# A change to a kernel

A Trainium2 kernel in Tile. Each change is traced through the code before it is run; then its result is given, and at the end why.

## The inputs

From the reference program:

~~~python
D_MODEL = 1024
BATCH = 1
SEQ = 512
DEPTH = 1
ATTN_HEADS = 8
HEAD_DIM = 64
ATTN_WIDTH = ATTN_HEADS * HEAD_DIM
CONV_WIDTH = D_MODEL - ATTN_WIDTH
CONV_KERNEL = 31
D_FF = 2816
FFN_KERNEL = 3
BLOCK_Q = 128
IN_WIDTH = 3 * ATTN_WIDTH + 2 * CONV_WIDTH
EPS = 1e-6
Q_BLOCK = 128
DA_HEADS = 4
DA_DIM = 64
NSA_HEADS = 8
NSA_GROUPS = 2
NSA_DIM = 64
NSA_CMP_BLOCK = 32
NSA_SEL_BLOCK = 64
NSA_TOPN = 16
NSA_WINDOW = 512
NSA_CMP_HIDDEN = 256
MEM_LEN = 256
CA_HEADS = 4
CA_DIM = 128
PEER_HEADS = 8
PEER_NKEYS = 128
PEER_EXPERTS = PEER_NKEYS * PEER_NKEYS
PEER_DKEY = 256
PEER_TOPK = 16
PEER_CHUNK = 128
DA_QK = DA_HEADS * 2 * DA_DIM
DA_V = DA_HEADS * 2 * DA_DIM
NSA_Q = NSA_HEADS * NSA_DIM
NSA_KV = 6 * NSA_GROUPS * NSA_DIM
NSA_G = NSA_HEADS * 3
IN_SIZES = (DA_QK, DA_QK, DA_V, NSA_Q, NSA_KV, NSA_G, D_MODEL, D_MODEL)
IN_TOTAL = DA_QK * 2 + DA_V + NSA_Q + NSA_KV + NSA_G + 2 * D_MODEL
_drawn_inputs = setup_inputs
def setup_inputs(seed=0):
    out = dict(first_inputs(seed))
    for name, value in second_inputs(seed + 1).items():
        if name != "x":
            out[name + "_2"] = value
    return out
def setup_inputs(seed=0):
    import zlib
    import numpy as np
    out = dict(_drawn_inputs(seed))
    spreads = {}
    factors = {'norm1_g': 4.583,
     'q_norm_g': 8.0,
     'k_norm_g': 8.0,
     'conv_dw_b': 5.653,
     'conv_ln_g': 5.972,
     'conv_ln_b': 8.0,
     'norm2_g': 4.765,
     'ffn_dw_b': 8.0,
     'norm_mix_2': 4.492,
     'diff_subln_2': 6.786,
     'nsa_cmp_pos_2': 3.713,
     'nsa_ck_w2_2': 2.725,
     'norm_cross_2': 8.0,
     'norm_mem_2': 8.0,
     'norm_ffn_2': 64.0,
     'norm_final_2': 8.061}
    for name, (base, spread) in spreads.items():
        noise = np.random.default_rng([zlib.crc32(name.encode()), seed]).standard_normal(out[name].shape)
        drawn = base * np.exp(spread * noise) if base else spread * noise
        out[name] = __import__('jax').numpy.asarray(drawn.astype(out[name].dtype))
    for name, factor in factors.items():
        out[name] = (out[name] * factor).astype(out[name].dtype)
    return out
~~~

## The kernel

This version passes the check below. Parts that the changes do not touch are left out, as marked.

~~~python
from contextlib import ExitStack
import concourse.bass as bass
import concourse.tile as tile
from concourse import mybir
from concourse.masks import make_identity
F32 = mybir.dt.float32
F32R = mybir.dt.float32r
BF16 = mybir.dt.bfloat16
I32 = mybir.dt.int32
U32 = mybir.dt.uint32
AF = mybir.ActivationFunctionType
ALU = mybir.AluOpType
AX = mybir.AxisListType
PSUM = bass.MemoryType.PSUM
DRAM = bass.MemoryType.DRAM
P = 128
S = 512
D = 1024
KB = D // P
NF = 22
EPS = 1e-6
NEG = -1.0e30
LAMBDA_INIT = 0.2
NT = 3
OFF = 3
FIRST = 8
TAPS0 = 4
TAPS = 6
ND = NT * P
NX = 64
NQ = P // NX
# ... lines 32 to 41 stand in the diff
class Stream:
    def __init__(self, nc, pool, chunks, raw_bufs, split_bufs):
        self.nc, self.pool, self.chunks = nc, pool, chunks
        self.raw_bufs, self.split_bufs = raw_bufs, split_bufs
        self.raw, self.parts = {}, {}
        self.nd = self.ns = self.ng = 0
        self.on_vector, self.all_vector = {"cw1": 2}, False
    def _load(self):
        i = self.nd
        key, ap, w = self.chunks[i]
        t = self.pool.tile([P, 1024], F32, name=f"wraw{i}", tag="wraw", bufs=self.raw_bufs)
        self.last_load = self.nc.sync.dma_start(t[:, :w], ap)
        self.raw[i] = t
        self.nd += 1
    def _split(self):
        i = self.ns
        while self.nd <= i:
            self._load()
        w = self.chunks[i][2]
        raw = self.raw.pop(i)
        hi = self.pool.tile([P, 1024], F32R, name=f"whi{i}", tag="whi", bufs=self.split_bufs)
        lo = self.pool.tile([P, 1024], F32R, name=f"wlo{i}", tag="wlo", bufs=self.split_bufs)
        self.nc.scalar.activation(hi[:, :w], raw[:, :w], AF.Copy)
        if self.all_vector or i % self.on_vector.get(self.chunks[i][0], 1) == 1:
            self.nc.vector.tensor_tensor(lo[:, :w], raw[:, :w], hi[:, :w].bitcast(F32), op=ALU.subtract)
        else:
            self.last_split = self.nc.gpsimd.tensor_tensor(lo[:, :w], raw[:, :w], hi[:, :w].bitcast(F32),
                                                           op=ALU.subtract)
        self.parts[i] = (hi, lo)
        self.ns += 1
    def ahead(self, loads, splits):
        while self.nd < min(len(self.chunks), self.ng + loads):
            self._load()
        while self.ns < min(len(self.chunks), self.ng + splits):
            self._split()
    def get(self, key):
        i = self.ng
        assert self.chunks[i][0] == key, (self.chunks[i][0], key)
        while self.ns <= i:
            self._split()
        r = self.parts.pop(i)
        self.ng += 1
        self.ahead(self.raw_bufs, self.split_bufs - 1)
        return r
class Kernel:
    def __init__(self, ctx, tc, a, out, stage=99, dbg=None):
        self.ctx, self.tc, self.nc, self.a, self.out = ctx, tc, tc.nc, a, out
        self.stage, self.dbg = stage, dbg or {}
        self.bgq = []
        self.cur_table, self.cur_users = None, []
    SETS = {AF.Exp: "natural_log_exp_and_others", AF.Ln: "natural_log_exp_and_others",
            AF.Silu: "silu_and_others", AF.Gelu: "gelu_and_others"}
    def act(self, out, in_, func, **kw):
        nc, tc = self.nc, self.tc
        name = self.SETS[func]
        if self.cur_table != name:
            with ExitStack() as after:
                for ins in self.cur_users:
                    after.enter_context(tc.issue_after(ins.ins))
                self.cur_load = nc.scalar.preload_act_table_set(name)
            self.cur_table, self.cur_users = name, []
        with tc.issue_after(self.cur_load.ins):
            self.cur_users.append(nc.scalar.activation(out, in_, func, **kw))
    def bg(self, n=1):
        while n > 0 and self.bgq:
            try:
                next(self.bgq[0])
                n -= 1
            except StopIteration:
                self.bgq.pop(0)
    def bg_all(self):
        while self.bgq:
            self.bg(1)
    def block(self, ps, hi, lo, x, kbs, start, stop):
        mm = self.nc.tensor.matmul
        sl = [slice(k * P, (k + 1) * P) for k in range(kbs)]
        for k in range(kbs):
            mm(ps, hi[:, sl[k]], x(k)[0], start=start and k == 0, stop=False)
            mm(ps, hi[:, sl[k]], x(k)[1], start=False, stop=False)
        for k in range(kbs):
# ... lines 122 to 127 left out
    def gemm(self, key, x, kbs=8, n=512, ps=None):
# ... lines 129 to 131 left out
        while done < kbs:
# ... lines 133 to 170 left out
    def run(self):
# ... lines 172 to 183 left out
        self.ws.ahead(1, 0)
        for db in range(KB):
            (nc.sync if db % 2 else nc.scalar).dma_start(self.xT[:, db, :], a["x"][db])
        self.ws.ahead(3, 1)
# ... lines 188 to 271 left out
    def mixer(self):
        tc, nc, a = self.tc, self.nc, self.a
        g1 = self.g["norm1_g"]
        with tc.tile_pool(name="mx", bufs=1) as mp, tc.tile_pool(name="mxp", bufs=1, space=PSUM) as pp:
# ... lines 276 to 349 left out
            def scaled_a(cb):
                glu[cb] = mp.tile([P, S], F32, name="ga", tag="tmp", bufs=5)
                nc.vector.tensor_tensor(glu[cb], pa.pop(cb), self.rstd, op=ALU.mult)
            def glu_b(cb):
# ... lines 354 to 362 left out
                nc.gpsimd.tensor_tensor(cpad[:, cb, 30:], glu.pop(cb), gb, op=ALU.mult)
# ... lines 364 to 418 left out
            def tail(b, sb):
                n = S - sb * P
                z = zs.pop((b, sb))
# ... lines 422 to 590 left out
    def mix2(self):
        tc, nc, a = self.tc, self.nc, self.a
        slopes = [2.0 ** -(h + 1) for h in range(8)]
        with tc.tile_pool(name="m2", bufs=1) as mp:
# ... lines 595 to 606 left out
            with tc.tile_pool(name="m2b", bufs=1) as bp, tc.tile_pool(name="m2bp", bufs=1, space=PSUM) as pp:
# ... lines 608 to 614 left out
                for nb in range(KB):
                    if nb + 1 < KB:
                        gate(nb + 1)
                    sg = [sgs.pop((nb, i)) for i in range(2)]
# ... lines 619 to 632 left out
    def attend2(self, mp, ap, pp, oa, slopes):
        tc, nc, a = self.tc, self.nc, self.a
        off = (0, 128, 384, 768)
        def scaled(key, name, tag, bufs, scale=None, dtype=F32):
# ... lines 637 to 703 left out
        def turn_a(h):
# ... lines 705 to 707 left out
            W0, W1 = Ws.pop((h, 0)), Ws.pop((h, 1))
# ... lines 709 to 715 left out
        def weigh_a(h):
            PT = PTs.pop(h)
# ... lines 718 to 729 left out
        def norm_a(h):
            o, sq = os_.pop(h)
# ... lines 732 to 803 left out
        def rows_b(i):
            Vb[i] = ap.tile([P, 4, P], F32, name=f"Vb{i}")
            to_rows(Vb[i], vts.pop(i))
# ... lines 807 to 848 left out
        def cmp_out(b):
            w = cm.pop(b)
# ... lines 851 to 863 left out
        def turn_b(b, s, i):
            W, r = Ws.pop((b, s, i)), sm.pop((b, s, i))
# ... lines 866 to 872 left out
        def weigh_b(b, i):
            PT = [PTs.pop((b, s, i)) for s in range(2)]
            av = avs[b]
            for kb in range(4):
# ... lines 877 to 881 left out
                if kb == 3 and i == 1:
                    nc.scalar.activation(obt[0][:, b, :], avs.pop(b), AF.Copy)
# ... lines 884 to 989 left out
    def cross(self):
        tc, nc, a = self.tc, self.nc, self.a
        c = 128 ** -0.5
        with tc.tile_pool(name="cx", bufs=1) as xp, tc.tile_pool(name="cxp", bufs=1, space=PSUM) as pp:
# ... lines 994 to 996 left out
                ps = self.gemm("cq", self.xg)
                if h == 0:
                    pr = pp.tile([P, S], F32, name="tr", tag="tr", bufs=2)
                    self.sums(pr, [self.ssq], self.ones)
                    self.rsq(self.rstd, pr, 1.0 / D, EPS, xp)
                q = xp.tile([P, S], F32, name="cq", tag="cq", bufs=2)
                nc.vector.tensor_tensor(q, ps, self.rstd, op=ALU.mult)
                W = xp.tile([P, 4, 256], F32, name="cW", tag="cW", bufs=2)
                m = xp.tile([P, 4], F32, name="cm", tag="cm", bufs=2)
                sm = xp.tile([P, 4], F32, name="csm", tag="csm", bufs=2)
                pss = []
                for j in range(2):
                    ps = pp.tile([P, 2, 256], F32, name="sc", tag="sc", bufs=3)
                    pss.append(ps)
                    for i in range(2):
                        qb = 2 * j + i
                        nc.tensor.matmul(ps[:, i, :], q[:, qb * P:(qb + 1) * P], self.mK[:, h, :],
                                         start=True, stop=True)
                    nc.vector.tensor_reduce(m[:, 2 * j:2 * j + 2], ps, axis=AX.X, op=ALU.max)
                nc.vector.tensor_scalar(m, m, -c, None, op0=ALU.mult)
                for qb in range(4):
                    self.act(W[:, qb, :], pss[qb // 2][:, qb % 2, :], AF.Exp, bias=m[:, qb:qb + 1],
                                         scale=c, accum_out=sm[:, qb:qb + 1])
                st[h] = W, sm
            def finish(h):
                W, r = st.pop(h)
                nc.vector.reciprocal(r, r)
                PT = xp.tile([P, 2, S], F32, name="cPT", tag="cPT", bufs=2)
                for qb in range(4):
                    nc.vector.tensor_scalar(W[:, qb, :], W[:, qb, :], r[:, qb:qb + 1], None, op0=ALU.mult)
                for j in range(2):
                    pt = pp.tile([P, 2, 2, P], F32, name="tr", tag="tr", bufs=2)
                    for i in range(2):
                        for mb in range(2):
                            nc.tensor.transpose(pt[:, mb, i, :], W[:, 2 * j + i, mb * P:(mb + 1) * P], self.ident)
                    nc.scalar.activation(PT[:, :, j * 256:(j + 1) * 256],
                                         pt.rearrange("p m i q -> p m (i q)"), AF.Copy)
                av = pp.tile([P, S], F32, name="av", tag="av", bufs=1)
                for mb in range(2):
                    nc.tensor.matmul(av, self.mV[:, mb, h * P:(h + 1) * P], PT[:, mb, :], start=(mb == 0), stop=(mb == 1))
                self.split(o[0][:, h, :], o[1][:, h, :], av)
            query(0)
            for h in range(1, 4):
                query(h)
                finish(h - 1)
            finish(3)
            for j in range(4):
                hi, lo = self.ws.get("co")
                for i in range(2):
                    nb = 2 * j + i
                    ps = self.pmm.tile([P, 512], F32, name="mm", tag="mm", bufs=2)
                    for kb in range(4):
                        sl = slice((i * 4 + kb) * P, (i * 4 + kb + 1) * P)
                        self.mm3(ps, (hi[:, sl], lo[:, sl]), (o[0][:, kb, :], o[1][:, kb, :]),
                                 start=(kb == 0), stop=(kb == 3))
                    nc.vector.tensor_tensor(self.xT[:, nb, :], ps, self.xT[:, nb, :], op=ALU.add)
                    self.norm_in(nb, self.xT[:, nb, :], self.g["norm_ffn_2"], self.xhi, self.xlo, self.ssq, xp)
    def peer(self):
        tc, nc, a = self.tc, self.nc, self.a
        dp = self.ctx.enter_context(tc.tile_pool(name="dram", bufs=1, space=DRAM))
        self.Gd = dp.tile([4 * NT, P, P, 32], F32, name="Gd")
        self.Ad = dp.tile([P, P, NU], F32, name="Ad")
        self.pieces = []
        self.last_gate = None
        self.nu, self.lag = P + NX, 6
        self.step, self.limit, self.total, self.credit = 0, 0, self.nu + P + 2 * self.lag, 0.0
        with tc.tile_pool(name="pe", bufs=1) as ep:
            self.gacc = ep.tile([P, D], F32, name="gacc")
            self.gw = ep.tile([P, P], F32, name="gw")
            self.gact = ep.tile([P, P], F32, name="gact")
            self.gidx = ep.tile([P, P], I32, name="gidx")
            self.xr = ep.tile([P, D], F32, name="xr")
            self.xact = ep.tile([P, NX], F32, name="xact")
            self.xidx = ep.tile([P, NX], I32, name="xidx")
            self.xx = ep.tile([P, D], F32, name="xx")
            self.us = [ep.tile([P, KB, NU], F32R, name=n) for n in ("ushi", "uslo")]
            self.gat = self.gathered(ep)
            with tc.tile_pool(name="pr", bufs=1) as rp, tc.tile_pool(name="prp", bufs=1, space=PSUM) as pp:
                e = self.route(ep, rp, pp)
            with tc.manual_schedule(engines={mybir.EngineType.PE}):
# ... lines 1077 to 1083 stand in the diff
        nc, a = self.nc, self.a
        lag = self.lag
        def fetch(tab, idx, k):
            t = ep.tile([P, D], F32, name="grow", tag="grow", bufs=7)
            with ExitStack() if self.ws.all_vector else self.tc.issue_after(self.ws.last_split.ins):
                nc.gpsimd.indirect_dma_start(out=t, out_offset=None, in_=tab.rearrange("a b d -> (a b) d"),
                                             in_offset=bass.IndirectOffsetOnAxis(ap=idx[:, k:k + 1], axis=0))
            return t
        def after():
            return self.tc.issue_after(self.last_gate.ins) if self.last_gate else ExitStack()
        def source(x):
            if self.xps is None:
                return
            for h in range(2):
                hs = slice(h * 512, (h + 1) * 512)
                nc.scalar.activation(self.xps[:, hs], x[:, hs], AF.Copy)
        jobs = [(self.xidx, k, self.xx, self.xact) for k in range(NX)]
        jobs += [(self.gidx, k, self.xr, self.gact) for k in range(P)]
        rows = {}
        for k in range(self.nu + lag):
            if k < self.nu:
                rows[k] = fetch(a["peer_ur_2"], *jobs[k][:2])
            if k >= lag:
                _, c, x, acc = jobs[k - lag]
                scr = ep.tile([P, D], BF16, name="gscr", tag="gscr", bufs=1)
                if k - lag in (0, NX):
                    source(x)
                x = x if self.xps is None else self.xps
                with after():
                    nc.vector.scalar_tensor_tensor(scr, rows.pop(k - lag), 1.0, x, op0=ALU.mult,
                                                   op1=ALU.mult, accum_out=acc[:, c:c + 1])
            if k == self.nu + lag - 1:
                self.act(self.gact, self.gact, AF.Gelu)
                nc.vector.tensor_tensor(self.gw, self.gw, self.gact, op=ALU.mult)
            yield
        for k in range(P + lag):
            if k < P:
                rows[k] = fetch(a["peer_v_2"], self.gidx, k)
            if k >= lag:
                with after():
                    nc.vector.scalar_tensor_tensor(self.gacc, rows.pop(k - lag), self.gw[:, k - lag:k - lag + 1],
                                                   self.gacc, op0=ALU.mult, op1=ALU.add)
            yield
    def fetch_step(self):
        next(self.gat)
        self.step += 1
    def fetch_steps(self, n):
        self.credit += n
        while self.credit >= 1.0 and self.step < min(self.limit, self.total):
            self.fetch_step()
            self.credit -= 1.0
        if self.step >= self.limit:
            self.credit = 0.0
    def route(self, ep, rp, pp):
        tc, nc, a = self.tc, self.nc, self.a
        sk = rp.tile([P, 16, P], F32, name="sk", tag="cand")
        self.xps = pp.tile([P, D], F32, name="xps")
        nc.sync.dma_start(sk, a["peer_sk"])
        iota_s = rp.tile([P, P], F32, name="iota", tag="tables")
        nc.gpsimd.iota(iota_s, pattern=[[1, P]], base=0, channel_multiplier=0, allow_small_or_imprecise_dtypes=True)
        tables = pp.tile([P, P + 16], F32, name="tables", tag="tables", bufs=1)
        iota, first = tables[:, :P], tables[:, P:]
        nc.vector.tensor_copy(iota, iota_s)
        xsum = rp.tile([P, NX], F32, name="xsum")
        nc.vector.tensor_reduce(xsum, self.ident.rearrange("p (q t) -> p t q", q=NQ), axis=AX.X, op=ALU.add)
        xblk = rp.tile([P, 2, 64], F32, name="xblk")
        nc.vector.memset(xblk, 0.0)
        tv = rp.tile([P, 4, 16, 16], F32, name="tv")
        tix = rp.tile([P, 4, 16, 16], U32, name="tix")
        mr = rp.tile([P, 256], F32, name="mr")
        def topk(v, ix, src, tmp):
            nc.vector.max(v[:, 0:8], src)
            nc.vector.max_index(ix[:, 0:8], v[:, 0:8], src)
            nc.vector.match_replace(tmp, v[:, 0:8], src, -3.0e38)
            nc.vector.max(v[:, 8:16], tmp)
            self.last_gate = nc.vector.max_index(ix[:, 8:16], v[:, 8:16], tmp)
        def query(b):
            ps = self.gemm("pq", self.xg)
            if b == 0:
                pr = pp.tile([P, S], F32, name="tr", tag="tr", bufs=1)
# ... lines 1164 to 1294 left out
        def gates(tb, p0=0, p1=4):
# ... lines 1296 to 1303 left out
            for x in range(first, end + 4, 4):
# ... lines 1305 to 1310 left out
                if k == 0:
                    self.write(len(self.pieces) - P // PIECE)
# ... lines 1313 to 1318 left out
                J, I = oh.pop(x)
# ... lines 1320 to 1322 left out
                def late(stg=stg, k=k, pg=pg, part=part):
                    nc.scalar.activation(stg[:, :, 4 * k:4 * k + 4], pg.rearrange("p c i -> p i c"), AF.Copy)
                    if k == 7:
                        for i0 in range(0, P, PIECE):
                            self.pieces.append((self.Gd[4 * (tb - 1) + part, :, i0:i0 + PIECE, :],
                                                stg[:, i0:i0 + PIECE]))
                yield GCOST
        def activate():
            while self.step < NX + self.lag:
# ... lines 1332 to 1342 left out
            for g in range(2):
                nc.tensor.matmul(pt[g * 64:(g + 1) * 64, 0, :NX], xblk[:, g], xsum, start=True, stop=True)
            ws = T[1][:, 2, :NX]
            nc.vector.tensor_tensor(ws, pt[:, 0, :NX], ws, op=ALU.mult)
            self.activated = True
            yield 1.0
        def both(main, side, every):
            for n, cost in enumerate(main, 1):
                yield cost
                if n % every == 0:
                    yield next(side, 0.0)
            yield from side
        def routing():
            self.pace = 2.2, 0.7
            yield from choose(1, 4, 4)
            self.limit = NX
            yield 7.0
            self.pace = 2.4, 1.25
            first = gates(1, NX // 32, 4)
            for _ in range(AHEAD):
                yield next(first)
            yield from both(first, early_choices(), 1)
            yield from both(late_gates(), last_choice(), 4)
            self.pace = 1.6, 2.0
            yield from gates(3)
        def early_choices():
            yield from choose(0)
            self.limit = self.total
            yield from choose(2)
        def last_choice():
            yield from activate()
            yield from choose(3)
        def late_gates():
            yield from gates(2)
            assert self.activated
            yield from gates(1, 0, NX // 32)
        e, work, credit = 0, routing(), 0.0
        self.pace = 2.2, 0.7
        with tc.manual_schedule(engines={mybir.EngineType.PE}):
            for b in range(8, 16):
                qt = query(b)
                if b >= 16 - EARLY:
                    self.stored_block(e, ep)
                    e += 1
                scores(b, qt[:, 0])
                if b == 8:
                    early = choose(1, 0, 4)
                for _ in range((1, 1, 1, 3, 1, 0, 0, 0)[b - 8]):
                    next(early)
                if b == 12:
                    self.limit = NX // 2
                self.fetch_steps(1.0)
            for _ in early:
                pass
            while work:
                self.stored_block(e, ep)
                credit += self.pace[0]
                while work and credit > 0.0:
                    cost = next(work, None)
                    if cost is None:
                        work = None
                    else:
                        credit -= cost
                e += 1
                self.fetch_steps(self.pace[1])
        return e
    def write(self, n):
        for _ in range(min(n, len(self.pieces))):
            with self.tc.issue_after(self.ws.last_load.ins):
                self.nc.sync.dma_start(*self.pieces.pop(0))
    def stored_block(self, e, ep):
        t = self.expert_block(e, ep)
        self.nc.scalar.dma_start(self.Ad[e], t)
        self.write(1)
    def combine(self, ep, e):
        tc, nc, a = self.tc, self.nc, self.a
        with tc.tile_pool(name="pv", bufs=1) as vp, tc.tile_pool(name="pvp", bufs=1, space=PSUM) as pp:
            self.ws.all_vector = True
            self.xps = None
            vh = self.cp.tile([P, 4, D], F32R, name="vh", tag="xhi")
# ... lines 1423 to 1434 stand in the diff
            def load(i):
                if i >= P:
                    return
                e = order[i]
                if i not in raw:
                    load_v(i)
                if i % GB == 0:
                    g = vp.tile([P, 4 * NT, GB, 32], F32, name="rgat", tag="rgat", bufs=2) if i else rgat
                    for b in ((slice(4 * NT - 1, 4 * NT),) if i == 0 else (slice(0, 4 * NT),)):
                        nc.sync.dma_start(g[:, b], self.Gd[b, :, e:e + GB, :].rearrange("b j i t -> j b i t"))
                    for c in range(GB):
                        gat[i + c] = g[:, :, c]
                if e < e0:
                    act[i] = vp.tile([P, NU], F32, name="ract", tag="ract", bufs=4)
                    nc.sync.dma_start(act[i], self.Ad[e])
            units = [P + P - e]
            def unit():
                units[0] -= 1
                left = self.total - self.step - self.credit
                self.fetch_steps(left / (units[0] - 6) if units[0] > 6 else left + 1.0)
            def fresh(i):
                if i < P and order[i] >= e0:
                    act[i] = self.expert_block(order[i], ep)
                    unit()
            def prep(i):
                if i >= P:
                    return
                r = raw.pop(i)
                nc.scalar.activation(vh[:, i % 4, :], r, AF.Copy)
                nc.vector.tensor_tensor(vl[:, i % 4, :], r, vh[:, i % 4, :].bitcast(F32), op=ALU.subtract)
                g = vp.tile([P, 512], F32, name="gg", tag="gg", bufs=2)[:, :ND]
                gt, x = gat.pop(i), NX // 32
                gb = g.rearrange("p (b t) -> p b t", t=32)
                nc.scalar.activation(gb[:, :x], gt[:, :x], AF.Copy)
                self.last_gate = nc.vector.tensor_tensor(gb[:, x:], gt[:, x:],
                                                         act.pop(i).rearrange("p (b t) -> p b t", t=32), op=ALU.mult)
                hi = vp.tile([P, ND], F32R, name="gahi", tag="gahi", bufs=4)
                lo = vp.tile([P, ND], F32R, name="galo", tag="galo", bufs=4)
                self.split(hi, lo, g)
                ga[i] = hi, lo
            mm = nc.tensor.matmul
            def add(i, tb, halves=(0, 1)):
                ts = slice(tb * P, (tb + 1) * P)
                hi, lo = ga[i]
                for h in halves:
                    ds = slice(h * 512, (h + 1) * 512)
                    for x, v in ((hi, vh), (hi, vl), (lo, vh)):
                        mm(acc[tb][h], x[:, ts], v[:, i % 4, ds], start=False,
                           stop=(i == P - 1 and x is lo), skip_group_check=True)
            rgat, i0 = vp.tile([P, 4 * NT, GB, 32], F32, name="rgat", tag="rgat", bufs=2), order[0]
            nc.sync.dma_start(rgat[:, :-1], self.Gd[:4 * NT - 1, :, i0:i0 + GB, :].rearrange("b j i t -> j b i t"))
            if e < e0:
                self.stored_block(e, ep)
                e += 1
            for tb in range(NT):
                for db in range(KB):
                    h, c = divmod(db, 4)
# ... lines 1492 to 1510 stand in the diff
            for i in range(P):
                load(i + 5)
                fresh(i + FLEAD)
                prep(i + LEAD)
                if i < P - LAST:
                    for tb in range(NT):
                        add(i, tb)
                unit()
            for tb in range(NT):
                for h in range(2):
                    for i in range(P - LAST, P):
                        add(i, tb, (h,))
            ng = ep.tile([P, D], F32, name="ng", tag="grow", bufs=7)
            nc.gpsimd.dma_start(ng, a["norm_final_2"].to_broadcast([P, D]))
            ss = vp.tile([P, 4, 2], F32, name="fss")
            rs = vp.tile([P, 4], F32, name="frs")
            rt = vp.tile([P, 2, 4], F32, name="frt")
            for tb, src in enumerate([[self.gacc[:, :512], self.gacc[:, 512:]]] + acc):
                for h in range(2):
                    sq = vp.tile([P, 512], F32, name="fsq", tag="gg", bufs=2)
                    nc.scalar.activation(sq, src[h], AF.Square, accum_out=ss[:, tb, h:h + 1])
                c = slice(tb, tb + 1)
                s, r, y, t = ss[:, tb, 0:1], rs[:, c], rt[:, 0, c], rt[:, 1, c]
                nc.vector.tensor_tensor(s, s, ss[:, tb, 1:2], op=ALU.add)
                self.act(y, s, AF.Ln, bias=self.eps_t, scale=1.0 / D)
                self.act(y, y, AF.Exp, scale=-0.5)
                nc.vector.scalar_tensor_tensor(t, s, EPS * D, y, op0=ALU.add, op1=ALU.mult)
                nc.vector.scalar_tensor_tensor(t, t, -0.5 / D, y, op0=ALU.mult, op1=ALU.mult)
                nc.vector.scalar_tensor_tensor(r, t, 1.5, y, op0=ALU.add, op1=ALU.mult)
                o = ep.tile([P, D], F32, name="o", tag="grow", bufs=7)
                for h in range(2):
                    ds = slice(h * 512, (h + 1) * 512)
                    nc.vector.scalar_tensor_tensor(o[:, ds], src[h], r, ng[:, ds], op0=ALU.mult, op1=ALU.mult)
                    (nc.sync if h else nc.scalar).dma_start(self.out[tb * P:(tb + 1) * P, ds], o[:, ds])
def blocks(w, nb=None):
    K, N = w.shape
    kb = K // 128
    return w.reshape(kb, 128, N // 128, 128).transpose(2, 1, 0, 3).reshape(N // 128, 128, kb * 128)
def cols(v):
    return v.reshape(-1, 128).T
def layout(i):
    import numpy as np
    o = {}
    o["x"] = i["x"][0].T.reshape(8, 128, 512)
    w = blocks(i["w_in"][0])
    q, k, v, ga, gb = ([n + b for b in range(4)] for n in (0, 4, 8, 12, 16))
    order = [ga[0], gb[0], q[0], k[0], ga[1], gb[1], v[0], q[1], k[1], ga[2], gb[2], q[2], k[2], v[1],
             ga[3], q[3], k[3], gb[3], v[2], v[3]]
    o["w_in"] = w[order]
    w = i["w_out"][0]
    o["w_out"] = np.concatenate([blocks(w[:512]), blocks(w[512:])]).reshape(8, 2, 128, 512).transpose(0, 2, 1, 3)
    o["w_out"] = o["w_out"].reshape(8, 128, 1024)
    w = blocks(i["w_up"][0])
    o["w_up"] = w[[j * 22 + b for b in range(22) for j in range(2)]]
    o["w_down"] = blocks(i["w_down"][0])
    for n in ("norm1_g", "norm2_g", "norm_mix_2", "norm_cross_2", "norm_mem_2", "norm_ffn_2"):
        o[n] = cols(i[n][0])
    o["conv_dw_w"] = i["conv_dw_w"][0].reshape(31, 4, 128).transpose(2, 1, 0)
    o["conv_dw_b"] = cols(i["conv_dw_b"][0])
    o["conv_ln_g"] = cols(i["conv_ln_g"][0])
    o["conv_ln_b"] = cols(i["conv_ln_b"][0])
    o["q_norm_g"] = i["q_norm_g"][0].reshape(64, 1)
    o["k_norm_g"] = i["k_norm_g"][0].reshape(64, 1)
    o["ffn_dw_w"] = i["ffn_dw_w"][0].reshape(3, 22, 128).transpose(2, 1, 0)
    o["ffn_dw_b"] = cols(i["ffn_dw_b"][0])
    w2 = i["w_in_2"][0]
    qa, ka, va, qb, kvb, gb, ga, gg = np.split(w2, np.cumsum([512, 512, 512, 512, 768, 24, 1024]), axis=1)
    o["w_va"] = blocks(va)
    o["w_qka"] = np.stack([blocks(qa), blocks(ka)], 1).reshape(8, 128, 1024)
    o["w_kvb"] = blocks(kvb)
    o["w_gb"] = gb.reshape(8, 128, 24).transpose(1, 0, 2).reshape(128, 192)
    o["w_qb"] = blocks(qb.reshape(1024, 2, 4, 64).transpose(0, 2, 1, 3).reshape(1024, 512))
    o["w_gate"] = np.stack([blocks(ga), blocks(gg)], 1).reshape(16, 128, 1024)
    wb = i["w_branch_b_2"][0].reshape(2, 4, 64, 1024).transpose(1, 0, 2, 3).reshape(512, 1024)
    o["w_branch"] = np.concatenate([blocks(i["w_branch_a_2"][0]), blocks(wb)], axis=2)
    o["w_out_2"] = blocks(i["w_out_2"][0])
    o["w_cross_q_2"] = blocks(i["w_cross_q_2"][0])
    kv = i["w_cross_kv_2"][0]
    o["w_ck"] = blocks(kv[:, :512])
    o["w_cv"] = kv[:, 512:].reshape(4, 2, 128, 512).transpose(0, 2, 1, 3).reshape(4, 128, 1024)
# ... lines 1591 to 1621 left out
~~~

## The check

Each version is built for the chip and then run in the instruction-level simulator with its race detector on. The run must end, and the outputs must be finite and agree with the reference within bounds. A version can fail by a data race, a semaphore race, a deadlock, NaN or inf, wrong values, a read of memory that it has not written, or a refusal by the build. The simulator fills memory that was never written with NaN and refuses most reads of bytes that still belong to an earlier tile. Tile gives a tile its slot at its first write; tiles of one tag take their slots in the order in which the code first writes them, while other ready work may be reordered; a deadlock over slots is found when the kernel is built. The race detector takes semaphore waits and drains, with what follows from them, as order. Queue order serves between TensorE's matmuls and transposes, except in the row-tile case below; on another engine it does not order a compute instruction's write after an earlier compute instruction's read, whatever the distance. It also counts as data races, when nothing orders them, two engines on one PSUM bank and 32-partition quadrant, reads included; two matmuls from different row tiles of one tiling mode into one bank and quadrant; and two Pool instructions in which different Q7 cores both read or both write the same 16 partitions, the cores being counted from each operand's start partition. A wait on an engine's compute instruction covers its earlier compute instructions. Most reads of SBUF or PSUM bytes last written under another tensor's name are refused, padding included.

## Change 1, to the kernel above

~~~diff
--- before.py
+++ after.py
@@ -32,10 +32,9 @@
 NU = ND - NX
 EARLY = 8
 GB = 8
-SBLK = 8
 PIECE = 64
 LEAD = 2
-FLEAD = 4
+FLEAD = 7
 LAST = 3
 GCOST = 0.85
 AHEAD = 3
@@ -1077,7 +1076,7 @@
                 self.combine(ep, e)
     def expert_block(self, e, pool):
         ps = self.gemm("u", lambda kb: (self.us[0][:, kb, :], self.us[1][:, kb, :]), n=NU)
-        t = pool.tile([P, NU], F32, name="act", tag="act", bufs=4)
+        t = pool.tile([P, NU], F32, name="act", tag="act", bufs=FLEAD)
         self.act(t, ps[:, :NU], AF.Gelu)
         return t
     def gathered(self, ep):
@@ -1423,12 +1422,8 @@
             vl = self.cp.tile([P, 4, D], F32R, name="vl", tag="xlo")
             acc = [[pp.tile([P, 512], F32, name=f"acc{tb}{h}") for h in range(2)] for tb in range(NT)]
             raw, act, gat, ga = {}, {}, {}, {}
-            e0 = min(P, e + max(len(self.pieces), SBLK))
-            old, new = list(range(0, e0 // GB * GB, GB)), list(range(e0 // GB * GB, P, GB))
-            order, no, nn = [], len(old), len(new)
-            while old or new:
-                o = (new if new and (not old or (2 * len(new) - 1) * no >= 2 * len(old) * nn) else old).pop(0)
-                order += range(o, o + GB)
+            e0 = -(-(e + len(self.pieces)) // GB) * GB
+            order = list(range(e0, P)) + list(range(e0))
             def load_v(i):
                 raw[i] = vraw[:, i % 4, :]
                 nc.sync.dma_start(raw[i], a["peer_v_2"][order[i]])
@@ -1492,19 +1487,20 @@
                     mm(acc[tb][h][:, c * P:(c + 1) * P], self.xT[:, db, (tb + 1) * P:(tb + 2) * P], self.ident,
                        start=(c == 0), stop=True, skip_group_check=True)
             vraw = self.cp.tile([P, 4, D], F32, name="vraw", tag="xT")
+            self.write(len(self.pieces))
             for i in range(4):
                 load_v(i)
             for i in range(4):
                 load(i)
-            for i in range(FLEAD):
-                fresh(i)
-            ahead = list(range(LEAD))
             while e < e0:
-                if ahead and e0 - e <= len(ahead):
-                    prep(ahead.pop(0))
                 self.stored_block(e, ep)
                 e += 1
                 unit()
+            ahead = list(range(LEAD))
+            for i in range(FLEAD):
+                if FLEAD - i <= len(ahead):
+                    prep(ahead.pop(0))
+                fresh(i)
             for i in ahead:
                 prep(i)
             load(4)
~~~

### Trace

1. The diff, hunk by hunk.
 - Constants: `SBLK` goes and `FLEAD` becomes 7.
 - `expert_block`: tag "act" in pool "pe" goes from 4 to 7 slots of [P, 320] F32.
 - `combine`: `e0` is rounded up to a multiple of `GB`. `order` becomes e0..127, then 0..e0-1. This changes the indices into `peer_v_2`, `Gd` and `Ad`.
 - Start of `combine`: `self.write(len(self.pieces))` is added before `load_v`. The stored blocks now precede all `fresh` calls, and `prep(0)`, `prep(1)` move in among the `fresh` calls.

2. Can `order` break a group? `load` fetches `self.Gd[b, :, e:e + GB, :]` when `i % GB == 0`. With e0 = 8m, 128 - e0 is also a multiple of 8, so both runs start on group boundaries. For e0 = 96, i = 0, 8, 16, 24 give e = 96, 104, 112, 120; i = 32 gives e = 0; i = 120 gives e = 88. Each `gat[i + c]` holds expert `order[i + c]`. The old `min(P, ...)` is gone, so e0 above 128 would need e + len(pieces) > 128. The final e depends on omitted `choose` costs. The main visible costs are three sets of gates, about 27 each, at paces 2.4 and 1.6, after eight early blocks. These alone leave e far below 120, but the total cannot be formed.

3. Does the "u" stream still match the expert numbers? `gemm("u", ...)` takes the next chunk whatever e is. After route, the first stored block takes chunk e, the `while e < e0` loop takes chunks up to e0-1, and `fresh(0)` takes e0 because `order[0]` = e0. `fresh` then climbs through e0+1 up to 127, and `if i < P and order[i] >= e0` stops it at i = 128 - e0. The sequence is increasing with no gap. Had `fresh` stayed ahead of the while loop, chunk e would have been used for expert e0; the moved loop closes that. The chunk list itself is in omitted lines, but the old version also consumed in increasing order: its order began with stored group 0, so its first four `fresh` calls did nothing.

4. Are the first `Gd` bytes written before `rgat` reads them? `rgat[:, :-1]` reads parts 0..10 at columns e0..e0+7, now most likely in the second half-piece (i0 = 64) rather than the first. Gates run as tb 1 parts 2,3; tb 2; tb 1 parts 0,1; tb 3. The last part is therefore 4*2+3 = 11, and pieces leave by `pop(0)`. Part 11 takes eight yields of 0.85 at pace 1.6, about four stored blocks, each calling `self.write(1)`. Part 10 contributes two pieces, and `write(len(self.pieces) - P // PIECE)` at k == 0 bounds what is older. Part 10 is thus drained before `combine`, even if its `late` ran one yield later. Only part 11 can remain, and `:-1` excludes it.

5. Is part 11 written before `load(0)` reads it? `load(0)` reads `slice(4 * NT - 1, 4 * NT)` at e0..e0+7. `self.write(len(self.pieces))` now comes before `load_v` and `load`, so both halves are in `Gd` in program order, and Tile orders the DRAM read after the write with a semaphore. `issue_after(self.ws.last_load.ins)` names an earlier instruction on the same sync engine, so the edge points backward. Later `self.write(1)` calls find an empty list and `min(n, 0)` is 0. Closed.

6. Do seven "act" slots suffice for the new lead? Stored blocks free their slots when the store to `Ad` ends. Then i = 0..4 fill five slots. At i = 5, 7-5 = 2 <= 2, so `prep(0)` runs before `fresh(5)`; at i = 6, 1 <= 1, so `prep(1)` runs before `fresh(6)`. Live afterwards: 2..6, five tiles. In the main loop i = 0 makes `fresh(7)` before `prep(2)`: live 2..7, six tiles. At i = 10: live 12..17, again six. Near the end of the fresh run the number shrinks. Seven covers it.

7. Can a cycle close through in-order PE? `fresh(i+7)` stands before `add(i)` on PE. Its "mm" bank (2 bufs) needs the Gelu of `fresh(i+5)`, whose slot needs `prep(i-2)`, whose "gahi" slot needs `add(i-6)`. That is already earlier on PE. At the start, `fresh(6)` needs a slot left by stored blocks or by nothing; `prep(0)` and `prep(1)` need only the first two of four "gahi" slots. No backward edge.

8. The other rings. `vraw[:, i % 4]`: `load(4)` overwrites slot 0 after `prep(0)`; `load(5)` overwrites slot 1 after `prep(1)`; in general `load(i+5)` follows `prep(i+1)`. "ract" with 4 slots: stored reads start at i = 128 - e0, and `load(i+5)` before `prep(i+2)` keeps i+2..i+5, four tiles. "rgat" with 2: `load(16)` comes at i = 11, when `prep(12)` has passed group 0. For e >= e0 no `ract` is allocated, and `act[i]` comes from `fresh`, at least four iterations before `prep`. The last `prep` is 127, and four "gahi" slots hold the trailing three experts.

9. Is `Ad[e]` written for every e < e0? Blocks 0..e-1 are stored in route, and e..e0-1 by the two places in `combine`. All stand before the main loop reads any, when i+5 reaches 128 - e0. If that distance were below 5, the early `load` would come before the while loop and could read `Ad[order[i]]` for small stored experts, already written. Closed.

10. Do the gathers still finish? `units` starts at 2P - e. The calls are one per while trip, one per fresh block and P in the main loop, matching it up to the uncounted first stored block. Below seven units left, `left + 1.0` exhausts `total`, so `gacc` is complete. `last_gate` always names an earlier VectorE instruction.

11. Does summing in another order alter the result? Seeds use `start=(c == 0)` and all adds use `start=False`, so the bits stay set in each bank. `stop` is tied to i == P-1. Only fp32 rounding order changes. PSUM stays at six acc banks plus two "mm".

12. Space. The growth is 3*1280 = 3840 bytes. Pool "pe" is now gacc, xr, xx 12288; gw, gact, gidx 1536; xact, xidx 512; us 20480; grow 28672; gscr 2048; act 8960: 74496 bytes. "pv" has rgat 24576, ract 5120, gg 4096, gahi and galo 12288, small tiles 96 (each padded to 32): 46176. Together 120672. xT, xhi and xlo add 49152, giving 169824 of about 212992. The stream rings (4096 per raw, 8192 per split pair), the other constants and the rest of the route pool are in omitted lines. The total cannot be formed; a refusal for space stays possible.

13. Weighing. The order, the stream, the slot counts and the DRAM writes all close. The riskiest new access is the `rgat` and `load(0)` read of `Gd` at e0..e0+7; `self.write(len(self.pieces))` closes the last part and the FIFO draining in route closes the others. What is left is 3840 bytes against an unseen total, and an e0 above 128, which the visible paces make unlikely. The forecast is a pass, with a space refusal as the main alternative.

Verdict before the run: it passes the check (chance of passing: 73 in 100).

### Result

The version passed the check. It also gave the right result on a Trainium2 chip.

## Why change 1 passed

A near version produced NaN or inf:

~~~text
NonfiniteError: Gd_8835 has 32768 nan elements, 100%
~~~

From that version to this one:

~~~diff
--- before.py
+++ after.py
@@ -1488,4 +1488,5 @@
                        start=(c == 0), stop=True, skip_group_check=True)
             vraw = self.cp.tile([P, 4, D], F32, name="vraw", tag="xT")
+            self.write(len(self.pieces))
             for i in range(4):
                 load_v(i)
~~~

The most fragile place is the first gate load. With `order = list(range(e0, P)) + list(range(e0))`, `load(0)` reads part 11, `slice(4 * NT - 1, 4 * NT)`, of `Gd` at columns e0 to e0+7. The code queues each part as two pieces of `PIECE` = 64 columns and `self.pieces.pop(0)` writes them in order. Before `load(0)`, the one `self.stored_block(e, ep)` in `combine` writes only one piece. The added `self.write(len(self.pieces))` empties the list first, so every column of `Gd` is written before the read, and Tile orders the DRAM read after the write.

The near version lacks exactly that line. Its message, "32768 nan elements, 100%", has the size of this one access: 1 part × 128 partitions × 8 columns × 32 = 32768. The message does not name the pair. Likely the single write covered columns 0 to 63, and e0 lay at 64 or above, in the piece that the `while e < e0` loop would write only after `load(0)`.

In the kernel before the change, `order` began with stored group 0, so the same load read columns 0 to 7, which that first piece likely already covered. The deciding rule, that a read must come after the write of its bytes in program order, comes from the code and the check's NaN fill.

The trace in hindsight. The forecast was right. Step 5 decided it: it placed `self.write(len(self.pieces))` before `load(0)`. Step 4 had isolated part 11 as the only one still queued and put e0 "most likely in the second half-piece"; the near run supports both, since exactly one part's 8 columns were NaN. Steps 2, 3 and 12 rested partly on left-out lines: the `choose` costs, the chunk list and the space total. The pass settles, for this build, that the stream matches, that the extra 3840 bytes fit and that e0 stays within bounds. The trace did not work out that without the line one write would cover only the first half.

To carry over. When a change reorders the reads of a DRAM buffer that is filled piece by piece from a queue, work out which piece the first read now falls in and count the writes issued before it in program order.
